# Finishing the last output chunk of the second FFN one token tile at a time, from the matmuls through the residual add to the store

A Trainium2 kernel in raw Bass, reviewed for correctness before it was run.

## The reference

~~~python
import math
import functools
import jax
import jax.numpy as jnp
from jax import lax
import numpy as np
D_MODEL = 2048
BATCH = 1
SEQ = 256
DEPTH = 2
N_EVEN = (DEPTH + 1) // 2
N_ODD = DEPTH // 2
N_MEM = 256
RMS_EPS = 1e-6
D_FF = 4 * D_MODEL
DN_HEADS = 8
DN_HEAD_DIM = 128
DN_WIDTH = DN_HEADS * DN_HEAD_DIM
DN_CONV = 3
DN_CHUNK = 64
SC_WIDTH = D_MODEL - DN_WIDTH
SC_CONV = 3
EV_IN = 4 * DN_WIDTH + 4 * DN_HEADS + 3 * SC_WIDTH
EV_OUT = DN_WIDTH + SC_WIDTH
DSA_PATTERNS = ((128, 1), (512, 4), (2048, 16))
DSA_GROUPS = len(DSA_PATTERNS)
DSA_HEADS_PER_GROUP = 4
DSA_HEAD_DIM = 128
DSA_HEADS = DSA_GROUPS * DSA_HEADS_PER_GROUP
DSA_QKV = DSA_HEADS * DSA_HEAD_DIM
DSA_OUT = DSA_HEADS_PER_GROUP * DSA_HEAD_DIM
REL_BUCKETS = 32
REL_MAX_DIST = 1024
NEG_INF = -1e30
RW_HEADS = 8
RW_HEAD_DIM = 64
RW_WIDTH = RW_HEADS * RW_HEAD_DIM
RW_DECAY_LORA = 64
RW_AAA_LORA = 64
RW_GATE_LORA = 128
RW_SPLITS = (RW_WIDTH, RW_WIDTH, RW_WIDTH, RW_DECAY_LORA, RW_DECAY_LORA, RW_AAA_LORA, RW_AAA_LORA, RW_GATE_LORA)
RW_IN = sum(RW_SPLITS)
RW_GN_EPS = 64e-5
OD_IN = 3 * DSA_QKV + RW_IN
OD_OUT = DSA_OUT + RW_WIDTH
XA_HEADS = 4
XA_HEAD_DIM = 128
XA_WIDTH = XA_HEADS * XA_HEAD_DIM
kernel_name = 'hybrid_deltanet_shortconv_dilated_rwkv7_encoder'
def rms_norm(x, g):
    xf = x.astype(jnp.float32)
    y = xf * lax.rsqrt(jnp.mean(xf * xf, axis=-1, keepdims=True) + RMS_EPS)
    return (y * g.astype(jnp.float32)).astype(x.dtype)
def l2_normalize(x):
    return x * lax.rsqrt(jnp.sum(x * x, axis=-1, keepdims=True) + 1e-6)
def centred_dwconv(x, w):
    k = w.shape[-1]
    rhs = jnp.transpose(w)[:, None, :].astype(x.dtype)
    return lax.conv_general_dilated(x, rhs, window_strides=(1,), padding=[(k // 2, k // 2)],
                                    dimension_numbers=('NWC', 'WIO', 'NWC'),
                                    feature_group_count=x.shape[-1])
def centred_token_shift(t):
    tp = jnp.pad(t, ((0, 0), (1, 1), (0, 0)))
    return 0.5 * (tp[:, :-2] + tp[:, 2:])
def t5_bucket(rel):
    half = REL_BUCKETS // 2
    max_exact = half // 2
    n = jnp.abs(rel)
    scaled = jnp.log(jnp.maximum(n, max_exact).astype(jnp.float32) / max_exact) / math.log(REL_MAX_DIST / max_exact)
    large = jnp.minimum(max_exact + (scaled * (half - max_exact)).astype(jnp.int32), half - 1)
    return jnp.where(rel > 0, half, 0) + jnp.where(n < max_exact, n, large)
def gated_delta_rule(q, k, v, g, beta):
    B, S, H, DK = q.shape
    DV = v.shape[-1]
    C = DN_CHUNK
    N = S // C
    def to_chunks(t):
        return jnp.swapaxes(t.reshape((B, N, C, H) + t.shape[3:]), 2, 3)
    qc, kc, vc = to_chunks(q), to_chunks(k), to_chunks(v)
    gc = jnp.cumsum(to_chunks(g), axis=-1)
    bc = to_chunks(beta)
    kb = kc * bc[..., None]
    vb = vc * bc[..., None]
    lower = jnp.tril(jnp.ones((C, C), dtype=bool))
    strict = jnp.tril(jnp.ones((C, C), dtype=bool), -1)
    diff = gc[..., :, None] - gc[..., None, :]
    decay = jnp.where(lower, jnp.exp(jnp.where(lower, diff, 0.0)), 0.0)
    a_mat = jnp.where(strict, jnp.einsum('bnhid,bnhjd->bnhij', kb, kc) * decay, 0.0)
    unit_lower = a_mat + jnp.eye(C, dtype=a_mat.dtype)
    solve = functools.partial(lax.linalg.triangular_solve, left_side=True, lower=True, unit_diagonal=True)
    u = solve(unit_lower, vb)
    w = solve(unit_lower, kb * jnp.exp(gc)[..., None])
    qk = jnp.where(lower, jnp.einsum('bnhid,bnhjd->bnhij', qc, kc) * decay, 0.0)
    def step(state, inp):
        q_i, k_i, u_i, w_i, g_i, qk_i = inp
        v_new = u_i - jnp.einsum('bhcd,bhde->bhce', w_i, state)
        o = (jnp.einsum('bhcd,bhde->bhce', q_i * jnp.exp(g_i)[..., None], state)
             + jnp.einsum('bhij,bhje->bhie', qk_i, v_new))
        g_last = g_i[..., -1:]
        state = (state * jnp.exp(g_last)[..., None]
                 + jnp.einsum('bhcd,bhce->bhde', k_i * jnp.exp(g_last - g_i)[..., None], v_new))
        return state, o
    xs = tuple(jnp.swapaxes(t, 0, 1) for t in (qc, kc, u, w, gc, qk))
    state0 = jnp.zeros((B, H, DK, DV), jnp.float32)
    _, o = lax.scan(step, state0, xs)
    return jnp.transpose(o, (1, 0, 3, 2, 4)).reshape(B, S, H, DV)
def even_mixer(h, w_in, w_out, conv_qkv, a_log, dt_bias, out_gain, conv_sc):
    B, S, _ = h.shape
    f32 = jnp.float32
    p = h @ w_in
    c1 = 3 * DN_WIDTH
    c2 = c1 + DN_WIDTH
    c3 = c2 + 4 * DN_HEADS
    qkv = jax.nn.silu(centred_dwconv(p[..., :c1], conv_qkv)).astype(f32)
    q, k, v = [t.reshape(B, S, DN_HEADS, DN_HEAD_DIM) for t in jnp.split(qkv, 3, axis=-1)]
    q = l2_normalize(q) * (DN_HEAD_DIM ** -0.5)
    k = l2_normalize(k)
    ab = p[..., c2:c3].astype(f32).reshape(B, S, 4, DN_HEADS)
    beta = jax.nn.sigmoid(ab[:, :, 0:2])
    g = -jnp.exp(a_log.astype(f32)) * jax.nn.softplus(ab[:, :, 2:4] + dt_bias.astype(f32))
    flip = lambda t: jnp.flip(t, axis=1)
    o_fwd = gated_delta_rule(q, k, v, g[:, :, 0], beta[:, :, 0])
    o_bwd = flip(gated_delta_rule(flip(q), flip(k), flip(v), flip(g[:, :, 1]), flip(beta[:, :, 1])))
    o = o_fwd + o_bwd
    o = o * lax.rsqrt(jnp.mean(o * o, axis=-1, keepdims=True) + RMS_EPS) * out_gain.astype(f32)
    gate = p[..., c1:c2].astype(f32).reshape(B, S, DN_HEADS, DN_HEAD_DIM)
    y_dn = (o * jax.nn.silu(gate)).reshape(B, S, DN_WIDTH).astype(h.dtype)
    b_gate, c_gate, u_in = jnp.split(p[..., c3:], 3, axis=-1)
    y_sc = b_gate * centred_dwconv(c_gate * u_in, conv_sc)
    return jnp.concatenate([y_dn, y_sc.astype(h.dtype)], axis=-1) @ w_out
def dilated_window_attention(q, k, v, bias, dil, n_side):
    B, S, H, E = q.shape
    f32 = jnp.float32
    L = S // dil
    blk = n_side
    nb = -(-L // blk)
    Lp = nb * blk
    def sub(t):
        return jnp.swapaxes(t.astype(f32).reshape(B, L, dil, H, E), 1, 2)
    qs, ks, vs = sub(q), sub(k), sub(v)
    qb = jnp.pad(qs, ((0, 0), (0, 0), (0, Lp - L), (0, 0), (0, 0))).reshape(B, dil, nb, blk, H, E)
    pad_kv = ((0, 0), (0, 0), (blk, Lp - L + blk), (0, 0), (0, 0))
    kp = jnp.pad(ks, pad_kv).reshape(B, dil, nb + 2, blk, H, E)
    vp = jnp.pad(vs, pad_kv).reshape(B, dil, nb + 2, blk, H, E)
    kw = jnp.concatenate([kp[:, :, 0:nb], kp[:, :, 1:nb + 1], kp[:, :, 2:nb + 2]], axis=3)
    vw = jnp.concatenate([vp[:, :, 0:nb], vp[:, :, 1:nb + 1], vp[:, :, 2:nb + 2]], axis=3)
    qi = jnp.arange(blk)[:, None]
    kj = jnp.arange(3 * blk)[None, :]
    rel = kj - blk - qi
    key_idx = jnp.arange(nb)[:, None, None] * blk + (kj - blk)[None]
    valid = (jnp.abs(rel) <= n_side)[None] & (key_idx >= 0) & (key_idx < L)
    bias_full = bias[:, jnp.clip(rel + n_side, 0, 2 * n_side)]
    logits = jnp.einsum('bdnqhe,bdnkhe->bdnhqk', qb, kw) * (E ** -0.5) + bias_full
    logits = jnp.where(valid[:, None], logits, NEG_INF)
    m = jnp.max(logits, axis=-1, keepdims=True)
    p = jnp.exp(logits - m)
    s = jnp.sum(p, axis=-1, keepdims=True)
    o = jnp.einsum('bdnhqk,bdnkhe->bdnqhe', p, vw) * jnp.swapaxes(1.0 / s, 3, 4)
    lse = jnp.swapaxes((m + jnp.log(s))[..., 0], 3, 4)
    o = jnp.swapaxes(o.reshape(B, dil, Lp, H, E)[:, :, :L], 1, 2).reshape(B, S, H, E)
    lse = jnp.swapaxes(lse.reshape(B, dil, Lp, H)[:, :, :L], 1, 2).reshape(B, S, H)
    return o, lse
def rwkv7_scan(r, w, k, v, a, b, reverse):
    B, S, H, N = r.shape
    def step(state, inp):
        r_t, w_t, k_t, v_t, a_t, b_t = inp
        sa = jnp.einsum('bhij,bhj->bhi', state, a_t)
        state = (state * w_t[:, :, None, :] + sa[..., None] * b_t[:, :, None, :]
                 + v_t[..., None] * k_t[:, :, None, :])
        return state, jnp.einsum('bhij,bhj->bhi', state, r_t)
    xs = tuple(jnp.moveaxis(t, 1, 0) for t in (r, w, k, v, a, b))
    _, y = lax.scan(step, jnp.zeros((B, H, N, N), jnp.float32), xs, reverse=reverse)
    return jnp.moveaxis(y, 0, 1)
def odd_mixer(h, w_in, w_out, qn, kn, rel_bias, mu, w0, w2, a0, a2, g2, k_k, k_a, r_k, ln_w, ln_b):
    B, S, _ = h.shape
    f32 = jnp.float32
    p = h @ w_in
    q, k, v = jnp.split(p[..., :3 * DSA_QKV], 3, axis=-1)
    q = rms_norm(q.reshape(B, S, DSA_HEADS, DSA_HEAD_DIM), qn)
    k = rms_norm(k.reshape(B, S, DSA_HEADS, DSA_HEAD_DIM), kn)
    v = v.reshape(B, S, DSA_HEADS, DSA_HEAD_DIM)
    outs, lses = [], []
    for gi, (window, dil) in enumerate(DSA_PATTERNS):
        n_side = window // (2 * dil)
        hs = slice(gi * DSA_HEADS_PER_GROUP, (gi + 1) * DSA_HEADS_PER_GROUP)
        offs = jnp.arange(-n_side, n_side + 1, dtype=jnp.int32) * dil
        bias = jnp.transpose(rel_bias[t5_bucket(offs), hs]).astype(f32)
        o_g, lse_g = dilated_window_attention(q[:, :, hs], k[:, :, hs], v[:, :, hs], bias, dil, n_side)
        outs.append(o_g)
        lses.append(lse_g)
    wts = jax.nn.softmax(jnp.stack(lses), axis=0)
    y_c = jnp.sum(wts[..., None] * jnp.stack(outs), axis=0).reshape(B, S, DSA_OUT)
    rw = p[..., 3 * DSA_QKV:]
    rw = (rw + mu * (centred_token_shift(rw) - rw)).astype(f32)
    r, kr, vr, wd_f, wd_b, ad_f, ad_b, gd = jnp.split(rw, np.cumsum(RW_SPLITS)[:-1].tolist(), axis=-1)
    heads = lambda t: t.reshape(B, S, RW_HEADS, RW_HEAD_DIM)
    kk = l2_normalize(heads(kr * k_k.astype(f32)))
    gate = jax.nn.sigmoid(gd) @ g2.astype(f32)
    rh, vh = heads(r), heads(vr)
    ys, bonuses = [], []
    for d, (wd, ad) in enumerate(((wd_f, ad_f), (wd_b, ad_b))):
        w_log = -jax.nn.softplus(-(w0[d].astype(f32) + jnp.tanh(wd) @ w2[d].astype(f32))) - 0.5
        decay = jnp.exp(-jnp.exp(w_log))
        a = jax.nn.sigmoid(a0[d].astype(f32) + ad @ a2[d].astype(f32))
        kdh = heads(kr * (1.0 + (a - 1.0) * k_a.astype(f32)))
        ys.append(rwkv7_scan(rh, heads(decay), kdh, vh, -kk, kk * heads(a), reverse=(d == 1)))
        bonuses.append(jnp.sum(rh * kdh * r_k.astype(f32), axis=-1, keepdims=True) * vh)
    y = ys[0] + ys[1]
    mean = jnp.mean(y, axis=-1, keepdims=True)
    var = jnp.mean(jnp.square(y - mean), axis=-1, keepdims=True)
    yn = ((y - mean) * lax.rsqrt(var + RW_GN_EPS)).reshape(B, S, RW_WIDTH) * ln_w.astype(f32) + ln_b.astype(f32)
    y_d = (yn + (bonuses[0] + bonuses[1]).reshape(B, S, RW_WIDTH)) * gate
    return jnp.concatenate([y_c.astype(h.dtype), y_d.astype(h.dtype)], axis=-1) @ w_out
def memory_cross_attention(h, mem_n, wq, wk, wv, wo, qn, kn):
    B, S, _ = h.shape
    M = mem_n.shape[1]
    q = rms_norm((h @ wq).reshape(B, S, XA_HEADS, XA_HEAD_DIM), qn)
    k = rms_norm((mem_n @ wk).reshape(B, M, XA_HEADS, XA_HEAD_DIM), kn)
    v = (mem_n @ wv).reshape(B, M, XA_HEADS, XA_HEAD_DIM)
    logits = jnp.einsum('bshe,bmhe->bhsm', q, k).astype(jnp.float32) * (XA_HEAD_DIM ** -0.5)
    p = jax.nn.softmax(logits, axis=-1)
    o = jnp.einsum('bhsm,bmhe->bshe', p.astype(v.dtype), v).reshape(B, S, XA_WIDTH)
    return o @ wo
def squared_relu_mlp(h, w1, w2):
    return jnp.square(jax.nn.relu(h @ w1)) @ w2
def setup_inputs(seed: int = 0) -> dict:
    key = jax.random.key(seed)
    ks = iter(jax.random.split(key, 48))
    f32 = jnp.float32
    D = D_MODEL
    NE, NO = N_EVEN, N_ODD
    def nrm(shape, scale):
        return jax.random.normal(next(ks), shape, f32) * scale
    def gain(shape):
        return 1.0 + 0.02 * jax.random.normal(next(ks), shape, f32)
    x = nrm((BATCH, SEQ, D), 1.0)
    mem = nrm((BATCH, N_MEM, D), 1.0)
    rel_bias = nrm((REL_BUCKETS, DSA_HEADS), 0.2)
    norm_mix = gain((DEPTH, D))
    norm_xattn = gain((DEPTH, D))
    norm_mem = gain((DEPTH, D))
    norm_ffn = gain((DEPTH, D))
    xa_wq = nrm((DEPTH, D, XA_WIDTH), D ** -0.5)
    xa_wk = nrm((DEPTH, D, XA_WIDTH), D ** -0.5)
    xa_wv = nrm((DEPTH, D, XA_WIDTH), D ** -0.5)
    xa_wo = nrm((DEPTH, XA_WIDTH, D), XA_WIDTH ** -0.5)
    xa_qn = gain((DEPTH, XA_HEAD_DIM))
    xa_kn = gain((DEPTH, XA_HEAD_DIM))
    ffn_w1 = nrm((DEPTH, D, D_FF), D ** -0.5)
    ffn_w2 = nrm((DEPTH, D_FF, D), D_FF ** -0.5)
    ev_w_in = nrm((NE, D, EV_IN), D ** -0.5)
    ev_w_out = nrm((NE, EV_OUT, D), EV_OUT ** -0.5)
    dn_conv = nrm((NE, 3 * DN_WIDTH, DN_CONV), DN_CONV ** -0.5)
    dn_a_log = jnp.log(jax.random.uniform(next(ks), (NE, 2, DN_HEADS), f32, 1.0, 16.0))
    dt = jnp.exp(jax.random.uniform(next(ks), (NE, 2, DN_HEADS), f32, math.log(1e-3), math.log(1e-1)))
    dn_dt_bias = dt + jnp.log(-jnp.expm1(-dt))
    dn_norm = gain((NE, DN_HEAD_DIM))
    sc_conv = nrm((NE, SC_WIDTH, SC_CONV), SC_CONV ** -0.5)
    od_w_in = nrm((NO, D, OD_IN), D ** -0.5)
    od_w_out = nrm((NO, OD_OUT, D), OD_OUT ** -0.5)
    ca_qn = gain((NO, DSA_HEAD_DIM))
    ca_kn = gain((NO, DSA_HEAD_DIM))
    rw_mu = jax.random.uniform(next(ks), (NO, RW_IN), f32, 0.0, 1.0)
    rw_w0 = -2.0 + nrm((NO, 2, RW_WIDTH), 0.5)
    rw_w2 = nrm((NO, 2, RW_DECAY_LORA, RW_WIDTH), 0.5 * RW_DECAY_LORA ** -0.5)
    rw_a0 = nrm((NO, 2, RW_WIDTH), 0.5)
    rw_a2 = nrm((NO, 2, RW_AAA_LORA, RW_WIDTH), 0.5 * RW_AAA_LORA ** -0.5)
    rw_g2 = nrm((NO, RW_GATE_LORA, RW_WIDTH), RW_GATE_LORA ** -0.5)
    rw_k_k = 0.85 + nrm((NO, RW_WIDTH), 0.02)
    rw_k_a = gain((NO, RW_WIDTH))
    rw_r_k = nrm((NO, RW_HEADS, RW_HEAD_DIM), 0.1)
    rw_ln_w = gain((NO, RW_WIDTH))
    rw_ln_b = nrm((NO, RW_WIDTH), 0.01)
    return {'x': x, 'mem': mem, 'rel_bias': rel_bias, 'norm_mix': norm_mix, 'norm_xattn': norm_xattn,
            'norm_mem': norm_mem, 'norm_ffn': norm_ffn, 'xa_wq': xa_wq, 'xa_wk': xa_wk, 'xa_wv': xa_wv,
            'xa_wo': xa_wo, 'xa_qn': xa_qn, 'xa_kn': xa_kn, 'ffn_w1': ffn_w1, 'ffn_w2': ffn_w2,
            'ev_w_in': ev_w_in, 'ev_w_out': ev_w_out, 'dn_conv': dn_conv, 'dn_a_log': dn_a_log,
            'dn_dt_bias': dn_dt_bias, 'dn_norm': dn_norm, 'sc_conv': sc_conv, 'od_w_in': od_w_in,
            'od_w_out': od_w_out, 'ca_qn': ca_qn, 'ca_kn': ca_kn, 'rw_mu': rw_mu, 'rw_w0': rw_w0,
            'rw_w2': rw_w2, 'rw_a0': rw_a0, 'rw_a2': rw_a2, 'rw_g2': rw_g2, 'rw_k_k': rw_k_k,
            'rw_k_a': rw_k_a, 'rw_r_k': rw_r_k, 'rw_ln_w': rw_ln_w, 'rw_ln_b': rw_ln_b}
def reference(x, mem, rel_bias, norm_mix, norm_xattn, norm_mem, norm_ffn, xa_wq, xa_wk, xa_wv, xa_wo,
              xa_qn, xa_kn, ffn_w1, ffn_w2, ev_w_in, ev_w_out, dn_conv, dn_a_log, dn_dt_bias, dn_norm,
              sc_conv, od_w_in, od_w_out, ca_qn, ca_kn, rw_mu, rw_w0, rw_w2, rw_a0, rw_a2, rw_g2,
              rw_k_k, rw_k_a, rw_r_k, rw_ln_w, rw_ln_b):
    for layer in range(DEPTH):
        i = layer // 2
        h = rms_norm(x, norm_mix[layer])
        if layer % 2 == 0:
            x = x + even_mixer(h, ev_w_in[i], ev_w_out[i], dn_conv[i], dn_a_log[i], dn_dt_bias[i],
                               dn_norm[i], sc_conv[i])
        else:
            x = x + odd_mixer(h, od_w_in[i], od_w_out[i], ca_qn[i], ca_kn[i], rel_bias, rw_mu[i],
                              rw_w0[i], rw_w2[i], rw_a0[i], rw_a2[i], rw_g2[i], rw_k_k[i], rw_k_a[i],
                              rw_r_k[i], rw_ln_w[i], rw_ln_b[i])
        x = x + memory_cross_attention(rms_norm(x, norm_xattn[layer]), rms_norm(mem, norm_mem[layer]),
                                       xa_wq[layer], xa_wk[layer], xa_wv[layer], xa_wo[layer],
                                       xa_qn[layer], xa_kn[layer])
        x = x + squared_relu_mlp(rms_norm(x, norm_ffn[layer]), ffn_w1[layer], ffn_w2[layer])
    return x
_drawn_inputs = setup_inputs
def setup_inputs(seed=0):
    import zlib
    import numpy as np
    out = dict(_drawn_inputs(seed))
    spreads = {}
    factors = {'rel_bias': 5.944,
     'norm_xattn': 8.0,
     'norm_mem': 8.0,
     'xa_qn': 8.0,
     'xa_kn': 8.0,
     'dn_norm': 7.691,
     'ca_qn': 8.0,
     'ca_kn': 8.0,
     'rw_w2': 3.732,
     'rw_k_k': 30.554,
     'rw_k_a': 8.0,
     'rw_ln_w': 8.0,
     'rw_ln_b': 29.275}
    for name, (base, spread) in spreads.items():
        noise = np.random.default_rng([zlib.crc32(name.encode()), seed]).standard_normal(out[name].shape)
        drawn = base * np.exp(spread * noise) if base else spread * noise
        out[name] = jnp.asarray(drawn.astype(out[name].dtype))
    for name, factor in factors.items():
        out[name] = (out[name] * factor).astype(out[name].dtype)
    return out
~~~

## The kernel before

This version passed the check below.

Parts that the change does not touch are left out, as marked.

~~~python
from contextlib import ExitStack
import concourse.bass as bass
from concourse import mybir
P = 128
D = 2048
S = 256
NT = S // P
KD = D // P
RAW = 4
SPLIT = 4
AHEAD = SPLIT
UNIT = 1024
BLOCK = 2 * UNIT
WORK = 19200
F_FF = 4 * D
RMS_EPS = 1e-6
ALU = mybir.AluOpType
ACT = mybir.ActivationFunctionType
F32 = mybir.dt.float32
F32R = mybir.dt.float32r
AX_X = mybir.AxisListType.X
MULT, ADD, SUB, MAX = ALU.mult, ALU.add, ALU.subtract, ALU.max
DN_H = 8
DN_W = DN_H * P
DSA_G = 3
DSA_HG = 4
DSA_H = DSA_G * DSA_HG
DILATIONS = (1, 4, 16)
N_SIDE = 64
N_BUCKETS = 32
MAX_DIST = 1024
NEG = -1e30
RW_H = 8
RW_N = 64
RW_W = RW_H * RW_N
RW_F = RW_W // P
KAPPA = 0.6065306597126334
GN_EPS = 64e-5
XA_H = 4
HEAD_SCALE = float(P) ** -0.5
LEVELS = 7
FF_TURNS = 4
FF_CHUNKS = 8
FF_UNITS = 64
GEMMS = [
# ... lines 46 to 50 left out
UNITS_OF = {name: units if isinstance(units, tuple) else (units,) * chunks for name, chunks, units in GEMMS}
EARLY = {"od_early": 2}
BEHIND = {"od_out": (4, 2)}
def units_before(name, c):
    return sum(UNITS_OF[name][:c])
def gemm_starts():
# ... lines 57 to 62 left out
CONST_COLS = [
# ... lines 64 to 67 left out
PARAM_COLS = [
# ... lines 69 to 74 left out
WIDE_COLS = [("w2", 512), ("a2", 512), ("g2", 512), ("w0", 1024), ("ln_w", 512), ("ln_b", 512)]
# ... lines 76 to 88 left out
def build(nc, x_in, mem_in, stream, small, wide, masks, bias_table, rel_bias, bias_line, bias_rows, x_out):
# ... lines 90 to 94 left out
    with ctx:
        def sem(name):
            return ctx.enter_context(nc.semaphore(name))
# ... lines 98 to 120 left out
        hT_at = at[0]
        hT = place("hT", [P, KD, 2, S], F32R)
        hT_hi, hT_lo = hT[:, :, 0, :], hT[:, :, 1, :]
        hwork = place("hwork", [P, 2 * KD * S], offset=hT_at)
        rwork = place("rwork", [P, 2 * SPLIT * UNIT], offset=hT_at - 8 * SPLIT * UNIT)
        work_at = at[0]
# ... lines 127 to 134 left out
        bank = [ctx.enter_context(nc.psum_tensor(f"bank{i}", [P, 512], F32)) for i in range(8)]
# ... lines 136 to 163 left out
        s_hi, s_lo = sem("s_hi"), sem("s_lo")
        s_used = sem("s_used")
        s_taken = [sem(f"s_taken{i}") for i in range(2)]
        s_dve, s_act, s_pool = sem("s_dve"), sem("s_act"), sem("s_pool")
        s_sq = sem("s_sq")
        s_ms = sem("s_ms")
        s_sd = sem("s_sd")
        s_xn = sem("s_xn")
        s_tr = sem("s_tr")
        s_hTh, s_hTl = sem("s_hTh"), sem("s_hTl")
        s_lsq, s_mm = sem("s_lsq"), sem("s_mm")
        s_mk_ms, s_mk_sd, s_mk = sem("s_mk_ms"), sem("s_mk_sd"), sem("s_mk")
        s_mk_tr, s_mkT = sem("s_mk_tr"), sem("s_mkT")
        s_xq, s_xss, s_xms, s_xsd = (sem(n) for n in ("s_xq", "s_xss", "s_xms", "s_xsd"))
        s_xlog, s_xnm, s_xexp, s_xp = sem("s_xlog"), sem("s_xnm"), sem("s_xexp"), sem("s_xp")
        s_xpt, s_xpt_a, s_xpt_d = sem("s_xpt"), sem("s_xpt_a"), sem("s_xpt_d")
        s_xo, s_xoh, s_xoT = sem("s_xo"), sem("s_xoh"), sem("s_xoT")
        s_um, s_ur, s_uh, s_u = sem("s_um"), sem("s_ur"), sem("s_uh"), sem("s_u")
        s_ysp, s_abw = sem("s_ysp"), sem("s_abw")
        s_gqk = sem("s_gqk")
        s_out = sem("s_out")
        iv_mt = [sem("iv_mt0"), sem("iv_mt1")]
        iv_p, iv_ps, iv_q, iv_t, iv_tt = (sem(n) for n in ("iv_p", "iv_ps", "iv_q", "iv_t", "iv_tt"))
        iv_f, iv_clear, iv_a = sem("iv_f"), sem("iv_clear"), sem("iv_a")
        s_ab, s_abv, s_ax, s_sp, s_g = (sem(n) for n in ("s_ab", "s_abv", "s_ax", "s_sp", "s_g"))
        s_cv, s_silu = sem("s_cv"), sem("s_silu")
        s_dsq, s_kvt, s_kv_a = sem("s_dsq"), sem("s_kvt"), sem("s_kv_a")
        s_head_pe, s_head_act, s_head_dve, s_stats = (sem(n) for n in ("s_head_pe", "s_head_act", "s_head_dve", "s_stats"))
        s_mask, s_kkq = sem("s_mask"), sem("s_kkq")
        s_pre, s_D, s_eg, s_AT, s_qtg, s_vb = (
            sem(n) for n in ("s_pre", "s_D", "s_eg", "s_AT", "s_qtg", "s_vb"))
        s_vn1, s_vn1s, s_S, s_Ss, s_kS, s_R, s_vn2, s_vn2s, s_o, s_os = (
            sem(n) for n in ("s_vn1", "s_vn1s", "s_S", "s_Ss", "s_kS", "s_R", "s_vn2", "s_vn2s", "s_o", "s_os"))
        s_oms, s_osd, s_y, s_yt, s_yT = (sem(n) for n in ("s_oms", "s_osd", "s_y", "s_yt", "s_yT"))
        s_bt_in, s_bias_m, s_bias_s, s_bias_out = (sem(n) for n in ("s_bt_in", "s_bias_m", "s_bias_s", "s_bias_out"))
        s_bias_in = [sem("s_bias_in0"), sem("s_bias_in1")]
        s_bias_line = sem("s_bias_line")
        s_pool_set = sem("s_pool_set")
        s_oss, s_oms0, s_osd0 = (sem(n) for n in ("s_oss", "s_oms0", "s_osd0"))
        s_rows = sem("s_rows")
        s_early, s_early_x = sem("s_early"), sem("s_early_x")
        s_ok, s_okt, s_okT_a, s_okT_d = (
            sem(n) for n in ("s_ok", "s_okt", "s_okT_a", "s_okT_d"))
# ... lines 207 to 215 left out
        NORMS = ["mix0", "mem0", "xattn0", "ffn0", "mix1", "mem1", "xattn1", "ffn1"]
        SCALED = ["mix0"]
        NORM_NO = {name: i for i, name in enumerate(NORMS)}
        TURNED = [name for name in NORMS if not name.startswith("mem")]
        TURN_NO = {name: i for i, name in enumerate(TURNED)}
        squares = W(8192, NT, D)
        diag = W(18944, NT, P)
        scale_rows = W(18688, S)
        memT = W(12288, KD, S)
        dve_chain, act_chain, pool_chain = Chain(nc.vector, s_dve), Chain(nc.scalar, s_act), Chain(nc.gpsimd, s_pool)
        dve_step, act_step, pool_step = dve_chain, act_chain, pool_chain
        def wait_chunks_taken(eng, chunk):
            for parity in range(2):
                n = (chunk + 1 - parity) // 2
                if n:
                    eng.wait_ge(s_taken[parity], 2 * n)
        ss, msq, sdv, rstd = st[:, 0:2], st[:, 2:4], st[:, 4:6], st[:, 6:8]
        mk_st = [[st[:, at + 8 * i:at + 8 + 8 * i] for i in range(4)] for at in (8, 704)]
# ... lines 234 to 238 left out
        mm_ms, mm_sd, mm_rs, mm_em = (st[:, 752 + 2 * i:754 + 2 * i] for i in range(4))
        mm_sq, mm_red, mm_ss = W(8192, KD, S), W(16384, S), aux[3][:, 0:2]
        lscr = W(18432, 512)
        def f32(ap):
# ... lines 243 to 251 left out
        def write_hi(act, u, turn=0):
            b = u // 2
            if u % 2 == 0:
                act.wait_ge(s_raw[b % RAW], turn * (FF_UNITS // 2 // RAW * 16) + (b // RAW + 1) * 16)
            if u >= SPLIT:
                act.wait_ge(s_used, turn * FF_UNITS + (u - SPLIT + 1))
            nc.scalar.activation(split_hi[:, u % SPLIT], raw[:, b % RAW, (u % 2) * UNIT:(u % 2 + 1) * UNIT],
                                 ACT.Copy).then_inc(s_hi, counted(u))
        def write_lo(dve, u, turn=0):
            b = u // 2
            dve.wait_ge(s_hi, turn * FF_UNITS + (u + 1))
            nc.vector.tensor_tensor(split_lo[:, u % SPLIT], raw[:, b % RAW, (u % 2) * UNIT:(u % 2 + 1) * UNIT],
                                    f32(split_hi[:, u % SPLIT]), SUB).then_inc(s_lo, counted(u))
# ... lines 265 to 267 left out
        def hi_upto(act, n):
            while next_hi[0] < min(n, n_units):
                if next_hi[0] not in early_units:
                    write_hi(act, next_hi[0])
                next_hi[0] += 1
        def lo_upto(dve, n):
            while next_lo[0] < min(n, n_units):
                if next_lo[0] not in early_units:
                    write_lo(dve, next_lo[0])
                next_lo[0] += 1
        class Gemm:
            def __init__(self, pe, name, turn=0, turns=(FF_CHUNKS, FF_UNITS)):
                self.pe, self.turn, self.turns = pe, turn, turns
                self.chunk0, self.unit0 = starts[name]
                self.name = name
            def unit(self, n):
                u = self.unit0 + n
                self.pe.wait_ge(s_lo, self.turn * self.turns[1] + (u + 1))
                return split_hi[:, u % SPLIT], split_lo[:, u % SPLIT]
            def banks(self, c):
                g = self.chunk0 + c
                if g >= 2:
                    self.pe.wait_ge(s_taken[g % 2], self.turn * self.turns[0] + g // 2 * 2)
                return bank[2 * (g % 2):2 * (g % 2) + 2]
            def row_chunk(self, c, lhsT, k_tiles=KD, k_ready=None, after_unit=None):
                acc = self.banks(c)
                for k in range(k_tiles):
                    if k_ready:
                        k_ready(k)
                    if k % 2 == 0:
                        w_hi, w_lo = self.unit(units_before(self.name, c) + k // 2)
                    cols = slice((k % 2) * 512, (k % 2 + 1) * 512)
                    for t in range(NT):
                        x_hi, x_lo = lhsT(k, t)
                        out = acc[t][:, :]
                        nc.tensor.matmul(out, lhsT=x_hi, rhs=w_hi[:, cols], start=k == 0, stop=False)
                        nc.tensor.matmul(out, lhsT=x_hi, rhs=w_lo[:, cols], start=False, stop=False)
                        m = nc.tensor.matmul(out, lhsT=x_lo, rhs=w_hi[:, cols], start=False, stop=k == k_tiles - 1)
                    if k % 2:
                        m.then_inc(s_used, counted(self.unit0 + units_before(self.name, c) + k // 2))
                        if after_unit:
                            after_unit(k // 2)
            def wide_chunk(self, c, k_ready=None):
                g = self.chunk0 + c
                self.banks(c)
                for i in range(4):
                    out = wide_bank(g, i)
                    for j in range(2):
                        w_hi, w_lo = self.unit(units_before(self.name, c) + 2 * i + j)
                        for kk in range(8):
                            k = 8 * j + kk
                            if k_ready and i == 0:
                                k_ready(k)
                            cols = slice(kk * P, (kk + 1) * P)
                            nc.tensor.matmul(out[:, :], lhsT=w_hi[:, cols], rhs=hT[:, k].rearrange("p two s -> p (two s)"),
                                             start=k == 0, stop=False)
                            m = nc.tensor.matmul(out[:, S:2 * S], lhsT=w_lo[:, cols], rhs=hT_hi[:, k, :],
                                                 start=False, stop=k == KD - 1)
                        m.then_inc(s_used, 1)
            def column_chunk(self, c, tiles=4, k_ready=None, after_unit=None):
                acc = self.banks(c)
                for i in range(tiles):
                    for j in range(2):
                        n = units_before(self.name, c) + 2 * i + j
                        w_hi, w_lo = self.unit(n)
                        used = 1
                        if (i, j) == (tiles - 1, 1) and tiles < 4:
                            used += 2 * (4 - tiles)
                            self.unit(n + used - 1)
                        for kk in range(8):
                            k = 8 * j + kk
                            if k_ready and i == 0:
                                k_ready(k)
                            cols = slice(kk * P, (kk + 1) * P)
                            out = acc[i // 2][:, (i % 2) * S:(i % 2 + 1) * S]
                            nc.tensor.matmul(out, lhsT=w_hi[:, cols], rhs=hT_hi[:, k, :], start=k == 0, stop=False)
                            nc.tensor.matmul(out, lhsT=w_hi[:, cols], rhs=hT_lo[:, k, :], start=False, stop=False)
                            m = nc.tensor.matmul(out, lhsT=w_lo[:, cols], rhs=hT_hi[:, k, :], start=False, stop=k == KD - 1)
                        m.then_inc(s_used, used)
                        if after_unit:
                            after_unit(2 * i + j)
        def wide_bank(g, i):
            return bank[2 * (g % 2) + 4 * (i // 2) + i % 2]
        def chunk_done(name, c):
            return starts[name][1] + units_before(name, c + 1)
        def chunk_banks(name, c):
            parity = (starts[name][0] + c) % 2
            return bank[2 * parity:2 * parity + 2], s_taken[parity]
        @block.sync
        def _(sp):
            sp.dma_start(x[:, :, :], x_in.rearrange("(t p) d -> p t d", p=P)).then_inc(s_x_in, 16)
            sp.dma_start(par[:, :], small).then_inc(s_load, 16)
            sp.dma_start(ident, masks[:, C["ident"]]).then_inc(s_load, 16)
            def load(b, slot):
                sp.dma_start(raw[:, slot, :], stream[b]).then_inc(s_raw[slot], 16)
            load(0, 0)
            sp.dma_start(const[:, P:], masks[:, P:]).then_inc(s_tables, 16)
            for slot in range(1, RAW):
                load(slot, slot)
            sp.wait_ge(s_bias_line, 16)
            sp.dma_start(bias_rows.rearrange("h p n -> p h n"),
                         bias_line.unsqueeze(0).broadcast_to([P, DSA_H, 512])).then_inc(s_bias_out, 16)
            with sp.Fori(1, n_units // 2 // RAW) as turn:
                for slot in range(RAW):
                    sp.wait_ge(s_lo, turn * (2 * RAW) + 2 * (slot - RAW + 1))
                    load(turn * RAW + slot, slot)
            for c in range(4):
                wait_chunks_taken(sp, n_chunks - 3 + c)
                cols = slice(c * 512, (c + 1) * 512)
                sp.dma_start(x_out.rearrange("(t p) d -> p t d", p=P)[:, :, cols], x[:, :, cols]).then_inc(s_out, 16)
            sp.wait_ge(s_out, 4 * 16)
        def pe_norm(pe, name):
            n, e = NORM_NO[name], SCALED.index(name) + 1
            pe.wait_ge(s_xn, e)
            for b in range(8):
                if n or b >= 4:
                    pe.wait_ge(s_hTl, 8 * n + b - 3)
                for i in range(2):
                    for t in range(NT):
                        k = 2 * b + i
                        m = nc.tensor.matmul(aux[b % 4][:, (2 * i + t) * P:(2 * i + t + 1) * P],
                                             lhsT=x[:, t, k * P:(k + 1) * P], rhs=diag[:, t, :], start=True, stop=True)
                m.then_inc(s_tr, 1)
        def gained(name, b):
            for i in range(2):
                k = 2 * b + i
                yield k, aux[b % 4][:, i * S:(i + 1) * S], par[:, Q[f"g_{name}"].start + k:Q[f"g_{name}"].start + k + 1]
        def act_norm(act, name, hT_free, between=None):
            n, e = NORM_NO[name], SCALED.index(name) + 1
            if n:
                act.wait_ge(s_tr, 8 * TURN_NO[name])
            nc.scalar.activation(squares[:, 0, :], x[:, 0, :], ACT.Square, accum_out=ss[:, 0:1]).then_inc(s_sq, 1)
            act.wait_ge(s_ms, e)
            nc.scalar.activation(sdv, msq, ACT.Sqrt).then_inc(s_sd, 1)
            act.wait_ge(s_used, hT_free)
            if between:
                between()
# ... lines 405 to 424 left out
        def aux_free(name, b):
            last = TURNED[TURN_NO[name] - 1]
            return 8 * NORM_NO[last] + b + 5
        def pe_turn(pe, name, batches, src):
            n = NORM_NO[name]
# ... lines 430 to 464 left out
        LATE_NO = {"xattn0": 1, "ffn0": 2, "mix1": 3, "xattn1": 4, "ffn1": 5}
# ... lines 466 to 473 left out
        def dve_late_scale(dve, name):
# ... lines 475 to 479 left out
            else:
                dve_step(nc.vector.tensor_scalar(lem, lms, RMS_EPS, None, MULT))
        def pe_hT(pe, name, tiles=KD):
            n = NORM_NO[name]
            pe.wait_ge(s_hTl, 8 * n + (tiles + 1) // 2)
# ... lines 485 to 510 left out
        def take_row_chunk(act, name, c, dst, scale=None):
            banks, taken = chunk_banks(name, c)
            hi_upto(act, chunk_done(name, c) + AHEAD)
            act.wait_ge(s_used, chunk_done(name, c))
            for t in range(NT):
                nc.scalar.activation(dst(t), banks[t][:, :], ACT.Copy, scale=scale(t) if scale else 1.0).then_inc(taken, 1)
# ... lines 517 to 547 left out
        xpT = W(12288, NT, XA_H, S)
        def pe_out_cross(pe, l, out_name, k_tiles, tile_of, k_ready, after_unit, early=0):
            out = Gemm(pe, out_name)
            out.row_chunk(0, tile_of, k_tiles=k_tiles, k_ready=k_ready, after_unit=after_unit)
# ... lines 552 to 579 left out
            for c in range(4):
                k_ready = None if c else lambda k: pe.wait_ge(s_xoT, 2 * l + 1 + k // 2)
                Gemm(pe, f"xa_o{l}").row_chunk(c, oT_tile, k_tiles=XA_H, k_ready=k_ready)
                if c:
# ... lines 584 to 624 left out
        XB = [1, 2, 3, 0]
# ... lines 626 to 629 left out
        def act_out_cross(act, l, out_name):
# ... lines 631 to 641 left out
            u = start[f"mem_k{l}"]
            act.wait_ge(s_used, chunk_done(out_name, 3))
            for b in range(8):
                act_hi_half(act, f"xattn{l}", b, hT_hi)
# ... lines 646 to 657 left out
            banks, taken = chunk_banks(f"xa_q{l}", 0)
            act.wait_ge(s_used, chunk_done(f"xa_q{l}", 0))
            act.wait_ge(s_gqk, 1)
            for b in range(2):
# ... lines 662 to 681 left out
            banks, taken = chunk_banks(f"mem_v{l}", 0)
            act.wait_ge(s_used, chunk_done(f"mem_v{l}", 0))
            act.wait_ge(s_mm, 6)
            for t in range(NT):
# ... lines 686 to 708 left out
        def dve_out_cross(dve, l, out_name):
# ... lines 710 to 745 left out
            for t in range(NT):
                own = slice(XA_H * t, XA_H * t + XA_H)
                m = nc.vector.tensor_scalar(xa_ms[:, own], aux[0][:, own], 1.0 / P, lem[:, t:t + 1], MULT, ADD)
            m.then_inc(s_xms, 1)
# ... lines 750 to 753 left out
            for n, b in enumerate(XB):
                t, hp = b // 2, b % 2
                j = slice(t * XA_H + 2 * hp, t * XA_H + 2 * hp + 2)
                dve.wait_ge(s_xlog, 4 * l + n + 1)
                dve_step(nc.vector.reduce_max(xa_mx[:, j], aux[b][:, :].rearrange("p (i m) -> p i m", i=2), AX_X))
                nc.vector.scalar_tensor_tensor(out=xa_nm[:, j], in0=xa_mx[:, j], scalar=-1.0, in1=xa_rq[:, j],
                                               op0=MULT, op1=MULT).then_inc(s_xnm, 1)
            for n, b in enumerate(XB):
                t, hp = b // 2, b % 2
                j = slice(t * XA_H + 2 * hp, t * XA_H + 2 * hp + 2)
                dve.wait_ge(s_xexp, 8 * l + 2 * n + 2)
                dve_step(nc.vector.reciprocal(xa_rs[:, j], xa_sum[:, j]))
# ... lines 766 to 787 left out
        def dve_add_to_x(dve, name, c):
            banks, taken = chunk_banks(name, c)
            lo_upto(dve, chunk_done(name, c) + AHEAD)
            dve.wait_ge(s_used, chunk_done(name, c))
            for t in range(NT):
                cols = x[:, t, c * 512:(c + 1) * 512]
                nc.vector.tensor_tensor(cols, cols, banks[t][:, :], ADD).then_inc(taken, 1)
        relu = W(16384, 2, UNIT)
        usq = W(12288, 4, UNIT)
        def u_tile(k, t):
            return u_hi[:, k, t * P:(t + 1) * P], u_lo[:, k, t * P:(t + 1) * P]
        def pe_ffn(pe, l):
            def one_turn(turn, last):
                mlp = Gemm(pe, f"ffn{l}", turn)
                def first_ready(k):
                    if turn == 0 and k == 8:
                        taken_of(pe, f"xa_o{l}", 3)
                        pe_turn(pe, f"ffn{l}", range(6, 8), x)
                    if k % 2 == 0:
                        pe_hT(pe, f"ffn{l}", k + 1)
                for c in range(4):
                    mlp.wide_chunk(c, k_ready=None if c else first_ready)
                def u_ready(k):
                    if k % 4 == 0:
                        pe.wait_ge(s_u, turn * 4 + (4 * FF_TURNS * l + k // 4 + 1))
                def turn_x(c, u):
                    if last and c > 4 and u == 1:
                        added_to_x(pe, l, c - 5)
                        pe_turn(pe, "mix1", range(2 * c - 10, 2 * c - 8), x)
                for c in range(4, 8):
                    mlp.row_chunk(c, u_tile, k_ready=u_ready if c == 4 else None, after_unit=lambda u, c=c: turn_x(c, u))
            for turn in range(FF_TURNS):
                one_turn(turn, l == 0 and turn == FF_TURNS - 1)
        def added_to_x(eng, l, piece):
            g = starts[f"ffn{l}"][0] + 4 + piece
            eng.wait_ge(s_taken[g % 2], (FF_TURNS - 1) * FF_CHUNKS + (g // 2 + 1) * 2)
        def split_in_turn(write, eng, l, c, turn, last, which=range(8)):
            u0 = starts[f"ffn{l}"][1] + AHEAD + 8 * c
            for u in range(u0 + which.start, u0 + which.stop):
                if not last or u + (FF_TURNS - 1) * FF_UNITS < n_units:
                    write(eng, u, turn)
        def act_ffn(act, l):
            name = f"ffn{l}"
            hi_upto(act, starts[name][1] + AHEAD)
            def one_turn(turn, last):
                for c in range(FF_CHUNKS):
                    if last and l == 0 and c > 4:
                        split_in_turn(write_hi, act, l, c, turn, last, range(3))
                        for b in range(2 * c - 10, 2 * c - 8):
                            act_hi_half(act, "mix1", b, hT_hi)
                        act_squares_of(act, c - 5)
                        split_in_turn(write_hi, act, l, c, turn, last, range(3, 8))
                        continue
                    split_in_turn(write_hi, act, l, c, turn, last)
                    if c >= 4:
                        continue
                    banks, taken = chunk_banks(name, c)
                    g = starts[name][0] + c
                    act.wait_ge(s_used, turn * FF_UNITS + chunk_done(name, c))
                    for i in range(4):
                        nc.scalar.activation(relu[:, c % 2, i * S:(i + 1) * S], wide_bank(g, i)[:, S:2 * S],
                                             ACT.Copy).then_inc(s_um, 1)
                    act.wait_ge(taken, turn * FF_CHUNKS + (g // 2 + 1) * 2)
                    nc.scalar.activation(relu[:, c % 2], relu[:, c % 2], ACT.Relu).then_inc(s_ur, 1)
                    act.wait_ge(s_ur, turn * 4 + (4 * FF_TURNS * l + c + 1))
                    nc.scalar.activation(usq[:, c], relu[:, c % 2], ACT.Square)
                    nc.scalar.activation(u_hi[:, 4 * c:4 * c + 4, :].rearrange("p k s -> p (k s)"), relu[:, c % 2],
                                         ACT.Square).then_inc(s_uh, 1)
            run_turns(act, l, one_turn)
            next_hi[0] += FF_TURNS * FF_UNITS
            if l == 0:
                for b in range(6, 8):
# ... lines 860 to 870 left out
        def run_turns(eng, l, one_turn):
            with eng.Fori(0, FF_TURNS - 1) as turn:
                one_turn(turn, False)
            one_turn(FF_TURNS - 1, True)
        def dve_ffn(dve, l):
            name = f"ffn{l}"
            lo_upto(dve, starts[name][1] + AHEAD)
            def one_turn(turn, last):
                for c in range(FF_CHUNKS):
                    if last and l == 0 and c > 4:
                        split_in_turn(write_lo, dve, l, c, turn, last, range(3))
                        for b in range(2 * c - 10, 2 * c - 8):
                            dve_lo_half(dve, "mix1", b, hT_hi, hT_lo)
                        split_in_turn(write_lo, dve, l, c, turn, last, range(3, 8))
                    else:
                        split_in_turn(write_lo, dve, l, c, turn, last)
                    if c < 4:
                        _, taken = chunk_banks(name, c)
                        for i in range(4):
                            dve.wait_ge(s_um, 4 * (turn * 4 + (4 * FF_TURNS * l + c)) + i + 1)
                            half = relu[:, c % 2, i * S:(i + 1) * S]
                            m = nc.vector.tensor_tensor(half, half, wide_bank(starts[name][0] + c, i)[:, 0:S], ADD)
                            if i % 2:
                                m.then_inc(taken, 1)
                        dve.wait_ge(s_uh, turn * 4 + (4 * FF_TURNS * l + c + 1))
                        nc.vector.tensor_tensor(u_lo[:, 4 * c:4 * c + 4, :].rearrange("p k s -> p (k s)"), usq[:, c],
                                                f32(u_hi[:, 4 * c:4 * c + 4, :].rearrange("p k s -> p (k s)")), SUB).then_inc(s_u, 1)
                        continue
                    banks, taken = chunk_banks(name, c)
                    dve.wait_ge(s_used, turn * FF_UNITS + chunk_done(name, c))
                    for t in range(NT):
                        cols = x[:, t, (c - 4) * 512:(c - 3) * 512]
                        nc.vector.scalar_tensor_tensor(out=cols, in0=banks[t][:, :], scalar=linv[:, t:t + 1], in1=cols,
                                                       op0=MULT, op1=ADD).then_inc(taken, 1)
            run_turns(dve, l, one_turn)
            next_lo[0] += FF_TURNS * FF_UNITS
            if l == 0:
                for b in range(6, 8):
                    dve_lo_half(dve, "mix1", b, hT_hi, hT_lo)
        SMALL, MASKS, HALF = 5, LEVELS - 1, P // 2
        HALVES = [slice(0, HALF), slice(HALF, P)]
        SIDES = [(HALVES[0], HALVES[1]), (HALVES[1], HALVES[0])]
        def side_of(ap, level, right):
            size = 1 << level
            if len(ap.shape) == 3:
                return ap.rearrange("p m (n two s) -> p m n two s", two=2, s=size)[:, :, :, int(right)]
            return ap.rearrange("p (n two s) -> p n two s", two=2, s=size)[:, :, int(right)]
        def level_mask(d, level):
            i = C["level"].start + (d * MASKS + level) * HALF
            return const[:, i:i + HALF].unsqueeze(1).broadcast_to([P, 4, HALF])
        def nth(group, level, d, first=0, count=LEVELS):
            return (group * count + level - first) * 2 + d + 1
        def iv_p_of(group, level, d):
# ... lines 924 to 930 left out
        def pool_inv_mask(pool, group, views, level, d):
            MT = views[3]
# ... lines 933 to 987 left out
        def act_inv(act, group, views, between):
            _, Tt, Pm, _, Tf = views
            for level in range(1, LEVELS):
                for d in range(2):
                    act.wait_ge(iv_p, iv_p_of(group, level, d))
                    if iv_p_of(group, level, d) > 2:
                        act.wait_ge(iv_q, iv_p_of(group, level, d) - 2)
                    rows = SIDES[d][1] if level == MASKS else slice(0, P)
                    nc.scalar.activation(Pm[rows, d], aux[d][rows, 0:4 * HALF].rearrange("p (m n) -> p m n", n=HALF),
                                         ACT.Copy).then_inc(iv_ps, 1)
# ... lines 998 to 1042 left out
        G = 12288
# ... lines 1044 to 1052 left out
        QKT = [M(2048, 2, 4, P), H(0, 2, 4, P)]
# ... lines 1054 to 1073 left out
        FIRST = (0, 1)
        N_SC = 6
# ... lines 1076 to 1090 left out
        def pe_even(pe):
# ... lines 1092 to 1142 left out
            pe_out_cross(pe, 0, "ev_out", KD, lambda k, t: hT_tile((SC_TILE + DN_TILE)[k // 2] + k % 2, t),
                         lambda k: pe.wait_ge(s_yT, k // 2 + 1), turn_heads)
        SC_TILE, DN_TILE = (4, 6, 12, 14), (0, 2, 8, 10)
        DN_GROUPS = 4
        OUT_BANK = (0, 0, 0, 2)
        PIECES = (("cum", "mask", "kk", "kq"), ("cum", "mask"))
        DN_PE = {'tail': (0, 1, 3, 7, 9), 'cum': (0, 13), 'mask': (2, 13), 'kk': (0,), 'kq': (10,)}
        DN_ACT = {'tail': (0, 1, 3), 'pre': (1, 7), 'diag': (9, 11)}
        DN_DVE = {'R': 1, 'out': 3, 'squares': 5, 'QKT': (5, 8), 'AT': (7, 9), 'first': (9, 11)}
# ... lines 1152 to 1279 left out
        def act_even(act):
# ... lines 1281 to 1296 left out
            for c in range(6):
                banks, taken = chunk_banks("ev_qkv", c)
                hi_upto(act, chunk_done("ev_qkv", c) + AHEAD)
                act.wait_ge(s_used, chunk_done("ev_qkv", c))
                if c >= 2:
                    act.wait_ge(s_cv, c - 1)
# ... lines 1303 to 1311 left out
            for c in range(2):
                banks, taken = chunk_banks("ev_gate", c)
                hi_upto(act, chunk_done("ev_gate", c) + AHEAD)
                act.wait_ge(s_used, chunk_done("ev_gate", c))
                for t in range(NT):
                    nc.scalar.activation(gate[:, t, c * 512:(c + 1) * 512], banks[t][:, :], ACT.Silu).then_inc(taken, 1)
# ... lines 1318 to 1320 left out
            def take_cgate(c):
                banks, taken = chunk_banks("ev_sc", c)
                act.wait_ge(s_used, chunk_done("ev_sc", c))
                if c:
                    wait_chunks_taken(act, starts["ev_sc"][0] + 2)
# ... lines 1326 to 1418 left out
        def dve_even(dve):
# ... lines 1420 to 1461 left out
            def take_gated(c):
                banks, taken = chunk_banks("ev_sc", c)
                wait_chunks_taken(dve, starts["ev_sc"][0] + c)
                dve.wait_ge(s_used, chunk_done("ev_sc", c))
                for b in range(2):
                    nc.vector.tensor_tensor(stage[0][:, 2 * b:2 * b + 2, 1:S + 1], cgate[:, 2 * b:2 * b + 2, :],
# ... lines 1468 to 1470 left out
            def take_output(c):
                banks, taken = chunk_banks("ev_sc", c)
                dve.wait_ge(s_used, chunk_done("ev_sc", c))
                for b in range(2):
                    at = 4 * (c // 3) + 2 * b
# ... lines 1476 to 1613 left out
        def pool_even(pool):
            pool_delta_masks(pool, 0)
            for hp in range(DN_GROUPS):
                for level in range(2, MASKS):
                    if hp == 0 and level == 4:
                        pool.wait_ge(s_used, chunk_done("ev_sc", 5))
                        for d in range(2):
                            pool_delta_pre(pool, 0, d)
# ... lines 1622 to 1637 left out
        NB = N_BUCKETS + 1
# ... lines 1639 to 1667 left out
        ITEMS = [(hg, t) for t in range(NT) for hg in range(DSA_HG)]
        def taken_of(eng, name, c):
            g = starts[name][0] + c
            eng.wait_ge(s_taken[g % 2], 2 * (g // 2 + 1))
        def pe_window(pe):
            def ready(k):
# ... lines 1674 to 1782 left out
        def act_window(act):
            act.wait_ge(s_gqk, 2)
            for c in range(3):
# ... lines 1786 to 1790 left out
                hi_upto(act, chunk_done("od_q", c) + AHEAD)
                act.wait_ge(s_used, chunk_done("od_q", c))
                if c == 2:
                    act.wait_ge(s_oss, 1)
# ... lines 1795 to 1847 left out
            hi_upto(act, starts["od_out"][1])
            act.wait_ge(s_used, chunk_done("od_v", 2))
            banks, taken = chunk_banks("od_v", 2)
            for t in range(NT):
# ... lines 1852 to 1863 left out
        def dve_window(dve):
# ... lines 1865 to 1909 left out
            for c, dst in enumerate((rT, krT, vrT, wagT)):
                lo_upto(dve, chunk_done("od_rw", c) + AHEAD)
                banks, taken = chunk_banks("od_rw", c)
                dve.wait_ge(s_used, chunk_done("od_rw", c))
                for b in range(2):
                    n = 1 if (c, b) == (3, 1) else 2
# ... lines 1916 to 1985 left out
        MAT = [V(0, 2, 4, 4, P) for V in (R, H)]
        RA = [V(4096, 2, NT, 2, P) for V in (R, H)]
# ... lines 1988 to 1994 left out
        SD = W(17408, 2, P)
# ... lines 1996 to 2004 left out
        def pe_rwkv(pe):
# ... lines 2006 to 2091 left out
            def in_first(u):
                if u == 1:
                    turn_heads(1)
                elif u == 3:
                    pe.wait_ge(s_early_x, 4)
            pe_out_cross(pe, 1, "od_out", 8, hT_tile, lambda k: pe.wait_ge(s_yT, 9 + k // 2), in_first, early=XA_H)
        def early_bank(c, t):
            return bank[{(1, 0): 3, (1, 1): 0, (2, 0): 7, (2, 1): 6}[c, t]]
        def early_block(c):
            return (starts["od_early"][1] if c == 1 else starts["od_out"][1] + BEHIND["od_out"][0]) // 2
        def pe_early(pe, c, t, tiles):
            b = early_block(c)
            for k in tiles:
# ... lines 2105 to 2108 left out
                if (c, t, k) == (1, 0, 0):
                    m.then_inc(s_used, 2)
                elif (c, t, k) == (1, 0, 1):
                    m.then_inc(s_hi, 2)
# ... lines 2113 to 2116 left out
        def dve_early(dve, c, t):
# ... lines 2118 to 2121 left out
            cols = x[:, t, c * 512:(c + 1) * 512]
            nc.vector.tensor_tensor(cols, cols, early_bank(c, t)[:, :], ADD).then_inc(s_early_x, 1)
        RW_PE = {'tail': (0, 1, 4, 8, 9, 10), 'cum': 0, 'pairs': (15, 21)}
        RW_ACT = {'tail': (0, 0, 1, 4, 5), 'pre': (1, 4), 'diag': (9, 11)}
        RW_DVE = {'state': 1, 'out': 4, 'mean': 5, 'variance': 8, 'scales': 9, 'pre': (4, 5), 'pairs': (7, 7, 9, 9), 'first': (9, 11)}
        RW_FIRST = {'keys': (1, 3, 3), 'bonus': (5, 11), 'bonus PE': 23}
# ... lines 2128 to 2165 left out
        def pe_rwkv_tail(pe, f, step):
# ... lines 2167 to 2216 left out
            else:
                pe.wait_ge(s_vn2s, f + 5)
                for t in range(NT):
                    d2 = 1 if t == 0 else 0
                    nc.tensor.matmul(bank[Y_BANK[f]][:, t * P:(t + 1) * P], lhsT=ra[:, d2, t, 1], rhs=SD[:, d2], start=True, stop=False)
                    for d in range(2):
                        U = U1 if t == FIRST_T[d] else U2
# ... lines 2224 to 2231 left out
        FIRST_T = (0, 1)
        Y_BANK = (1, 1, 1, 2)
# ... lines 2234 to 2620 left out
def kernel(**inputs):
# ... lines 2622 to 2702 left out
    aps = [nc.dram_tensor(name, v.shape, mybir.dt.from_np(v.dtype), kind="ExternalInput").ap()
           for name, v in arrays.items()]
    out = nc.dram_tensor("out", (S, D), F32, kind="ExternalOutput").ap()
    line = nc.dram_tensor("bias_line", (DSA_H, 512), F32, kind="Internal").ap()
    scratch = nc.dram_tensor("bias_rows", (DSA_H, P, 512), F32, kind="Internal").ap()
# ... lines 2708 to 2711 left out
~~~

## The change

The kernel's tail is a serial chain: the last 512-column chunk of the second FFN's down projection, its add into `x`, and the store of those columns. The change runs the last weight unit of that chunk token tile by token tile, so the first 128 tokens finish before the second 128. A new semaphore, `s_end`, lets the vector engine add the first half while TensorE still works on the second. The final store is split in two, so the first half leaves early.

~~~diff
--- before.py
+++ after.py
@@ -181,8 +181,9 @@
         s_um, s_ur, s_uh, s_u = sem("s_um"), sem("s_ur"), sem("s_uh"), sem("s_u")
         s_ysp, s_abw = sem("s_ysp"), sem("s_abw")
         s_gqk = sem("s_gqk")
         s_out = sem("s_out")
+        s_end = sem("s_end")
         iv_mt = [sem("iv_mt0"), sem("iv_mt1")]
         iv_p, iv_ps, iv_q, iv_t, iv_tt = (sem(n) for n in ("iv_p", "iv_ps", "iv_q", "iv_t", "iv_tt"))
         iv_f, iv_clear, iv_a = sem("iv_f"), sem("iv_clear"), sem("iv_a")
         s_ab, s_abv, s_ax, s_sp, s_g = (sem(n) for n in ("s_ab", "s_abv", "s_ax", "s_sp", "s_g"))
@@ -288,11 +289,11 @@
                 g = self.chunk0 + c
                 if g >= 2:
                     self.pe.wait_ge(s_taken[g % 2], self.turn * self.turns[0] + g // 2 * 2)
                 return bank[2 * (g % 2):2 * (g % 2) + 2]
-            def row_chunk(self, c, lhsT, k_tiles=KD, k_ready=None, after_unit=None):
+            def row_chunk(self, c, lhsT, k_tiles=KD, k_ready=None, after_unit=None, by_token=False):
                 acc = self.banks(c)
-                for k in range(k_tiles):
+                for k in range(k_tiles - 2 if by_token else k_tiles):
                     if k_ready:
                         k_ready(k)
                     if k % 2 == 0:
                         w_hi, w_lo = self.unit(units_before(self.name, c) + k // 2)
@@ -306,8 +307,18 @@
                     if k % 2:
                         m.then_inc(s_used, counted(self.unit0 + units_before(self.name, c) + k // 2))
                         if after_unit:
                             after_unit(k // 2)
+                if by_token:
+                    w_hi, w_lo = self.unit(units_before(self.name, c) + k_tiles // 2 - 1)
+                    for t in range(NT):
+                        for k in range(k_tiles - 2, k_tiles):
+                            cols = slice((k % 2) * 512, (k % 2 + 1) * 512)
+                            x_hi, x_lo = lhsT(k, t)
+                            nc.tensor.matmul(acc[t][:, :], lhsT=x_hi, rhs=w_hi[:, cols], start=False, stop=False)
+                            nc.tensor.matmul(acc[t][:, :], lhsT=x_hi, rhs=w_lo[:, cols], start=False, stop=False)
+                            m = nc.tensor.matmul(acc[t][:, :], lhsT=x_lo, rhs=w_hi[:, cols], start=False, stop=k == k_tiles - 1)
+                        m.then_inc(s_used if t else s_end, 1)
             def wide_chunk(self, c, k_ready=None):
                 g = self.chunk0 + c
                 self.banks(c)
                 for i in range(4):
@@ -370,13 +381,17 @@
             with sp.Fori(1, n_units // 2 // RAW) as turn:
                 for slot in range(RAW):
                     sp.wait_ge(s_lo, turn * (2 * RAW) + 2 * (slot - RAW + 1))
                     load(turn * RAW + slot, slot)
-            for c in range(4):
+            for c in range(3):
                 wait_chunks_taken(sp, n_chunks - 3 + c)
                 cols = slice(c * 512, (c + 1) * 512)
                 sp.dma_start(x_out.rearrange("(t p) d -> p t d", p=P)[:, :, cols], x[:, :, cols]).then_inc(s_out, 16)
-            sp.wait_ge(s_out, 4 * 16)
+            g = n_chunks - 1
+            for t in range(NT):
+                sp.wait_ge(s_taken[g % 2], g // 2 * 2 + t + 1)
+                sp.dma_start(x_out[t * P:(t + 1) * P, 3 * 512:], x[:, t, 3 * 512:]).then_inc(s_out, 16)
+            sp.wait_ge(s_out, 5 * 16)
         def pe_norm(pe, name):
             n, e = NORM_NO[name], SCALED.index(name) + 1
             pe.wait_ge(s_xn, e)
             for b in range(8):
@@ -814,9 +829,10 @@
                     if last and c > 4 and u == 1:
                         added_to_x(pe, l, c - 5)
                         pe_turn(pe, "mix1", range(2 * c - 10, 2 * c - 8), x)
                 for c in range(4, 8):
-                    mlp.row_chunk(c, u_tile, k_ready=u_ready if c == 4 else None, after_unit=lambda u, c=c: turn_x(c, u))
+                    mlp.row_chunk(c, u_tile, k_ready=u_ready if c == 4 else None, after_unit=lambda u, c=c: turn_x(c, u),
+                                  by_token=(l, turn, c) == (1, FF_TURNS - 1, 7))
             for turn in range(FF_TURNS):
                 one_turn(turn, l == 0 and turn == FF_TURNS - 1)
         def added_to_x(eng, l, piece):
             g = starts[f"ffn{l}"][0] + 4 + piece
@@ -896,10 +912,16 @@
                         nc.vector.tensor_tensor(u_lo[:, 4 * c:4 * c + 4, :].rearrange("p k s -> p (k s)"), usq[:, c],
                                                 f32(u_hi[:, 4 * c:4 * c + 4, :].rearrange("p k s -> p (k s)")), SUB).then_inc(s_u, 1)
                         continue
                     banks, taken = chunk_banks(name, c)
-                    dve.wait_ge(s_used, turn * FF_UNITS + chunk_done(name, c))
+                    halved = last and (l, c) == (1, 7)
+                    if not halved:
+                        dve.wait_ge(s_used, turn * FF_UNITS + chunk_done(name, c))
                     for t in range(NT):
+                        if halved and t == 0:
+                            dve.wait_ge(s_end, 1)
+                        elif halved:
+                            dve.wait_ge(s_used, turn * FF_UNITS + chunk_done(name, c))
                         cols = x[:, t, (c - 4) * 512:(c - 3) * 512]
                         nc.vector.scalar_tensor_tensor(out=cols, in0=banks[t][:, :], scalar=linv[:, t:t + 1], in1=cols,
                                                        op0=MULT, op1=ADD).then_inc(taken, 1)
             run_turns(dve, l, one_turn)
~~~

## The check

The check is the build for the chip, then a run in the instruction-level simulator with its race detector on. The run must end, and the outputs must be finite and agree with the reference within bounds. The ways it can end:

A. it passes
B. a data race: two accesses to the same memory (SBUF, PSUM or DRAM) that nothing orders, a PSUM bank conflict among them
C. a semaphore race: a wait that different increments can meet, or an increment or clear that is not ordered with a wait and can change what the wait sees
D. deadlock or hang: instructions wait on each other for ever, whether the build finds the cycle, the simulator stops, or the run times out
E. NaN or inf turns up in an output or on the way
F. wrong values: finite, but they differ from the reference by more than the check allows
G. a read of memory that was never written or still holds another tile's data, or an access out of bounds
H. the build refuses the kernel: no space, an operand or instruction that the hardware rules do not allow, or a check of the builder such as low-precision accumulation
I. the chip stops the program with an error

## The review, before the run

**Matmul coverage.** With `by_token`, the main loop covers k = 0..13. The tail covers k = 14, 15 for t = 0, then for t = 1.
- The tail's unit index is `units_before(...) + k_tiles // 2 - 1`, offset 7 in the chunk. The old loop fetched the same unit at k = 14, with the same `s_lo` wait.
- The column slices are 0:512 and 512:1024, as before.
- `start=False` throughout is right because k = 0 opened both banks, and `stop` falls on k = 15 for each t. Each bank sees the same products in the same order, so the sums are unchanged.
- The skipped callbacks are harmless: `k_ready` is None for c = 7, and `turn_x` acts only when `last` is true, which for the PE needs l == 0.

**Selection on both sides.** PE turns are a Python `range`, so `(l, turn, c) == (1, FF_TURNS - 1, 7)` is a plain comparison. On the vector engine, `halved = last and (l, c) == (1, 7)` is true only in the unrolled `one_turn(FF_TURNS - 1, True)`. Exactly one chunk takes the new path on each side.

**`s_used`.** Before, the last unit added `counted(u)`; now the t = 1 matmul adds a literal 1. `counted` is not shown. It appears to compensate for early units, which belong to `od_early` and `od_out`, both before `ffn1`. The last unit of all should therefore count 1, and the total is unchanged. The vector wait `turn * FF_UNITS + chunk_done(name, c)` can be met only by the t = 1 increment. No later unit waits for this slot.

**`s_end`.** There is one increment, on the k = 15, t = 0 matmul, and one wait for 1. Matmuls complete in issue order, as the Trainium skill's TensorE page states, so the increment covers every earlier write to `acc[0]`. The old code relied on the same order when the t = 1 increment released bank 0.

**PSUM.** The vector engine reads `banks[0]` while the PE writes `acc[1]`. Each is its own `psum_tensor` of [P, 512] fp32, one full 2 KiB bank. The engines are in different banks, and bank 0's accumulation group has stopped.

**Residual `x`.** The previous vector write of these columns came from turn 2. The PE has since waited on `s_taken` past that write, so `s_end` carries the ordering that `s_used` carried. `linv` was already used by c = 4..6.

**`s_taken` and the store.** With g = n_chunks - 1, there are g // 2 earlier chunks of that parity, each giving 2 increments. The waits are therefore base + 1 for t = 0 and base + 2 for t = 1. Base + 2 equals the old `wait_chunks_taken(sp, n_chunks)` target for that parity. The t = 0 and t = 1 increments, and those of the last turn's chunk 5, all come from the vector engine in order, so base + 1 cannot be met early. The loop over c = 0..2 still waits for n_chunks - 3, - 2 and - 1 chunks, covering the other parity and base.

The t = 0 store reads `x[:, 0, 1536:]` while the vector engine writes `x[:, 1, 1536:]`; these bytes are disjoint. Source and destination are both [128, 512]. The `x_out` regions do not overlap.

**`s_out`.** Three stores plus two make 5 × 16 = 80, which matches `5 * 16`. Only the full total is waited for, so mixed completions cannot mislead it.

**Deadlock.** Before waiting on `s_end`, the vector engine's `split_in_turn` writes `ffn1` units 60..63, so the PE's wait for unit 63 is satisfied. The PE needs nothing from the vector engine between t = 0 and t = 1.

**Resources.** One semaphore is added. About 110 are visible and a few dozen may be in omitted lines, against the 256 on the core, of which some are reserved.

**Least trusted place:** the literal 1 in `m.then_inc(s_used if t else s_end, 1)` standing in for `counted`. If that call returned more than 1 here, the final vector wait would hang.

Chances: A 95%, B 1%, C 1%, D 1%, E 0.3%, F 0.7%, G 0.3%, H 0.5%, I 0.2%.

Forecast: A.

## The result

The version passed the check. It also gave the right result on a Trainium2 chip.

## Which parts matter

Each of these was run through the same check:

- the change without its part at lines 310 to 310 (from `def wide_chunk(self, c, k_ready=None):`) of the kernel before: deadlocked ("DeadlockException: Deadlock detected! / simulate(): machine quiescent with 7 timeline(s) still parked — deadlock: /   core 0 I-146: parked on SemWait { wait: SyncWait { sync_type: semaphore, id: 110, ant_name: Some("s_taken0"), wait_mode: sem_ge_imm, wait_value: Some(113), wait_reg: None }, receive_overhead_ns: 0 }")
- the change without its part at lines 378 to 378 (from `sp.wait_ge(s_out, 4 * 16)`) of the kernel before: deadlocked ("DeadlockException: Deadlock detected! / simulate(): machine quiescent with 5 timeline(s) still parked — deadlock: /   core 0 I-24646: parked on SemWait { wait: SyncWait { sync_type: semaphore, id: 150, ant_name: Some("s_out"), wait_mode: sem_ge_imm, wait_value: Some(64), wait_reg: None }, receive_overhead_ns: 0 }")
- the change without its part at lines 818 to 902 (from `mlp.row_chunk(c, u_tile, k_ready=u_ready if c == 4 else None, after_un`) of the kernel before: passed the check

## Why

**Tail matmuls.** The shortened loop covers k = 0..13. The block under `if by_token:` adds k = 14 and 15 for t = 0, then for t = 1, all with `start=False` onto banks that k = 0 opened. Each bank gets the same products in the same order as before. Run without that block, the change deadlocked.

The missing increment is the `row_chunk` line `m.then_inc(s_used if t else s_end, 1)`. Next comes the vector engine's `dve.wait_ge(s_end, 1)`, whose add increments `taken`. Last in the chain is `sp.wait_ge(s_taken[g % 2], g // 2 * 2 + t + 1)`. The message shows a wait for `s_taken0` to reach 113, which is this line at t = 0. That timeline waits for the vector add, and the add waits for an increment that no instruction makes. The message does not show where the other six parked timelines stood.

**The numbers behind 113.** 113 on `s_taken0` gives `g // 2 * 2` = 112 with g even, so g = 112 and n_chunks = 113. `wait_chunks_taken(sp, 112)` asks for 112 on each parity. The two halves then ask for 113 and 114. Before the last chunk, `banks` makes the PE wait for 112 on the same semaphore, so every older increment is in before the t = 0 sum can exist. The vector engine's t = 0 add comes before its t = 1 add, so the t = 0 store cannot pass early. Writing `+ t` instead of `+ t + 1` would let that store read `x` while the add may still be writing it (not run).

**Bank 0 read beside bank 1 write.** With even g, `acc` is bank 0 and bank 1. `s_end` is attached to the last t = 0 matmul (k = 15), after every write to bank 0. The vector engine waits on `s_used` before reading bank 1. Waiting on `s_end` alone for both halves would let the vector engine read bank 1 while it may still be being written (not run). The race detector was on, and the full version passed.

**Literal 1 on `s_used`.** `counted` is not printed. The wait for `turn * FF_UNITS + chunk_done(name, c)` was met in the full run, so an increment of 1 is enough here.

**Store count.** Three stores plus two halves give 80, which is `5 * 16`. With the split store left out, three stores gave 48 against the old wait for 64, and the message shows that wait on `s_out`.

**Selection on both engines.** The PE chooses with `(l, turn, c) == (1, FF_TURNS - 1, 7)`, and the vector engine with `last and (l, c) == (1, 7)`. Both are Python values at build time, and both name the one unrolled last chunk. If only the vector side had matched, `s_end` would never rise (not run).

**Independence of the store.** Without the part at lines 818 to 902, the version passed. The split store therefore needs only `s_taken`, and the early half of the matmul and add is not needed for a right result.

**Semaphores.** The messages give ids 110 for `s_taken0` and 150 for `s_out`, which is exactly the spacing of the names in the code. Counting on in that order makes `s_end` 151 and `s_okT_d` 216, before the left-out lines. The build accepted the total.

**Not settled.** No timing is shown, so nothing says whether the tail became shorter. What `counted` returns in general is not shown. The near-miss slips above were not run.

## On a chip

A right result on a Trainium2 chip is reported, so little stays open for this input; repeated runs and the time saved are not shown. The Trainium skill's PSUM page says that two engines in one bank and quadrant at once raise an error. The code avoids that at the overlap by having the vector engine read bank 0 while TensorE writes bank 1.

## The review in hindsight

The review was right. The deciding step was its count of `s_taken`: "The waits are therefore base + 1 for t = 0 and base + 2 for t = 1", tied to the old target for that parity. The deadlock run without the tail block shows the value 113, which is base + 1 with base 112. The second decisive step was that `s_end` is raised by the last t = 0 matmul and that the two halves lie in different banks.

Its least trusted place, the literal 1 in place of `counted`, was a fair choice, because that function is not printed; the pass closes it for this chunk.

There is one small weakness. The semaphore headroom was a loose guess, "About 110 are visible and a few dozen may be in omitted lines". The visible count is right, but the ids in the later messages put the last visible name at 216, so if ids run to 255 the margin is smaller than the guess implied. It did not change the outcome.

For why base + 1 cannot be met early, the review used the vector engine's in-order increments. The PE's own `banks` wait for 112 closes the point for the older increments more directly; that t = 0 counts before t = 1 still rests on the vector engine's order.

## What to carry to other kernels

When the last step of a pipeline is split into halves, recount every semaphore in the chain: the new producer's increment, the consumer's wait for each half, and the total that the final store waits for. Two of the three runs that lost a part deadlocked, one on a missing increment and one on a total that the remaining stores could not reach; the third lost the selection on both engines together and passed. Attach the half's signal to the last matmul that writes its bank, and keep the halves in different PSUM banks if one is to be read while the other is written. Check that both engines select the same trip for the split path.
